# A change to a kernel

A Trainium2 kernel in Tile. Each change is traced through the code before it is run; then its result is given, and at the end why.

## The inputs

From the reference program:

~~~python
D_MODEL = 1024
BATCH = 1
SEQ = 512
DEPTH = 1
DEC_BATCH = 8
DEC_SEQ = 8
PAST_LEN = 4096
PAGE_SIZE = 128
CHUNK = 128
GM_WIDTH = D_MODEL
GM_GROUPS = 8
GM_GROUP_DIM = GM_WIDTH // GM_GROUPS
RET_HEADS = 8
RET_DK = D_MODEL // RET_HEADS
RET_DV = 2 * RET_DK
RET_QK = RET_HEADS * RET_DK
RET_V = RET_HEADS * RET_DV
D_FF = 2816
N_MOD = 9
EPS = 1e-6
ROPE_BASE = 10000.0
IN_SIZES = (GM_WIDTH, GM_WIDTH, RET_QK, RET_QK, RET_V, RET_V, D_MODEL, D_MODEL)
IN_COLS = sum(IN_SIZES)
SPLIT_POINTS = tuple(int(s) for s in np.cumsum(IN_SIZES)[:-1])
kernel_name = "hybrid_gmlp_retention_macaron_adaln_step"
_drawn_inputs = setup_inputs
def setup_inputs(seed: int = 0) -> dict:
    key = jax.random.key(seed)
    ks = jax.random.split(key, 32)
    f32 = jnp.float32
    def nrm(k, shape, scale):
        return jax.random.normal(k, shape, f32) * scale
    def gain(k, shape):
        return 1.0 + 0.02 * jax.random.normal(k, shape, f32)
    return {
        "x_prompt": nrm(ks[0], (BATCH, SEQ, D_MODEL), 1.0),
        "x_sample": nrm(ks[1], (DEC_BATCH, DEC_SEQ, D_MODEL), 1.0),
        "state_ret": nrm(ks[2], (DEPTH, DEC_BATCH, RET_HEADS, RET_DK, RET_DV), 0.5),
        "c_prompt": nrm(ks[3], (BATCH, D_MODEL), 1.0),
        "c_sample": nrm(ks[4], (DEC_BATCH, D_MODEL), 1.0),
        "w_ada": nrm(ks[5], (DEPTH, D_MODEL, N_MOD * D_MODEL), 0.5 * D_MODEL ** -0.5),
        "b_ada": nrm(ks[6], (DEPTH, N_MOD * D_MODEL), 0.01),
        "n1_g": gain(ks[7], (DEPTH, D_MODEL)),
        "w1_gate": nrm(ks[8], (DEPTH, D_MODEL, D_FF), D_MODEL ** -0.5),
        "w1_up": nrm(ks[9], (DEPTH, D_MODEL, D_FF), D_MODEL ** -0.5),
        "w1_down": nrm(ks[10], (DEPTH, D_FF, D_MODEL), D_FF ** -0.5),
        "nm_g": gain(ks[11], (DEPTH, D_MODEL)),
        "w_in": nrm(ks[12], (DEPTH, D_MODEL, IN_COLS), D_MODEL ** -0.5),
        "gm_ln_g": gain(ks[13], (DEPTH, GM_WIDTH)),
        "gm_ln_b": nrm(ks[14], (DEPTH, GM_WIDTH), 0.01),
        "gm_ws": nrm(ks[15], (DEPTH, GM_GROUPS, CHUNK, CHUNK), CHUNK ** -0.5),
        "gm_bs": gain(ks[16], (DEPTH, GM_GROUPS, CHUNK)),
        "w_a": nrm(ks[17], (DEPTH, GM_WIDTH, D_MODEL), GM_WIDTH ** -0.5),
        "w_b": nrm(ks[18], (DEPTH, RET_V, D_MODEL), RET_V ** -0.5),
        "w_o": nrm(ks[19], (DEPTH, D_MODEL, D_MODEL), D_MODEL ** -0.5),
        "n2_g": gain(ks[20], (DEPTH, D_MODEL)),
        "w2_gate": nrm(ks[21], (DEPTH, D_MODEL, D_FF), D_MODEL ** -0.5),
        "w2_up": nrm(ks[22], (DEPTH, D_MODEL, D_FF), D_MODEL ** -0.5),
        "w2_down": nrm(ks[23], (DEPTH, D_FF, D_MODEL), D_FF ** -0.5),
        "final_g": gain(ks[24], (D_MODEL,)),
    }
def setup_inputs(seed=0):
    import zlib
    import numpy as np
    out = dict(_drawn_inputs(seed))
    spreads = {}
    factors = {'n1_g': 8.0,
     'gm_ln_g': 20.668,
     'gm_ln_b': 43.274,
     'gm_bs': 172.276,
     'n2_g': 23.904,
     'final_g': 23.395,
     'w_b': 3.228}
    for name, (base, spread) in spreads.items():
        noise = np.random.default_rng([zlib.crc32(name.encode()), seed]).standard_normal(out[name].shape)
        drawn = base * np.exp(spread * noise) if base else spread * noise
        out[name] = __import__('jax').numpy.asarray(drawn.astype(out[name].dtype))
    for name, factor in factors.items():
        out[name] = (out[name] * factor).astype(out[name].dtype)
    return out
~~~

## The kernel

This version passes the check below. Parts that the changes do not touch are left out, as marked.

~~~python
from contextlib import ExitStack
import concourse.bass as bass
import concourse.tile as tile
from concourse import bass_utils, mybir
from concourse.masks import make_identity
from concourse._compat import with_exitstack
F32 = mybir.dt.float32
F32R = mybir.dt.float32r
AF = mybir.ActivationFunctionType
ALU = mybir.AluOpType
PSUM = bass.MemoryType.PSUM
DRAM = bass.MemoryType.DRAM
P = 128
D = 1024
KC = D // P
NP = 512
NB = 8
LS = 8
NS = NB * LS
T = NP + NS
# ... lines 21 to 23 left out
HEADS = 8
DV = 256
# ... lines 26 to 33 left out
HALF = (slice(0, H), slice(H, T))
# ... lines 35 to 73 left out
def layer_kernel(ctx: ExitStack, tc: tile.TileContext, a):
    nc = tc.nc
    PE, DVE, ACT, POOL = nc.tensor, nc.vector, nc.scalar, nc.gpsimd
# ... lines 77 to 83 left out
    def nm(s):
        count[0] += 1
        return f"{s}_{count[0]}"
# ... lines 87 to 92 left out
    def slot(shape, dt=F32):
        turn[1] += 1
        if now["slu"] and turn[1] % (NSLOT + NSLOT2) < NSLOT2:
            return now["slu"].tile(shape, dt, tag="c", name=nm("c"), bufs=NSLOT2)
        return now["sl"].tile(shape, dt, tag="c", name=nm("c"), bufs=now["slots"])
# ... lines 98 to 102 left out
        return pp.tile([P, 512], F32, tag="ps", name=nm("ps"), bufs=8)
# ... lines 104 to 122 left out
    def split_w(raw, eng=None):
        hi, lo = high_low(list(raw.shape[1:]))
        ACT.copy(out=hi, in_=raw)
        (eng or DVE).tensor_tensor(out=lo, in0=raw, in1=hi.bitcast(F32), op=ALU.subtract)
        return hi, lo
    def load_w(src, k0, kc, c0, cols, eng=None):
        return split_w(load_raw(src, k0, kc, c0, cols), eng)
    def split(hi, lo, src):
        ACT.copy(out=hi, in_=src)
        DVE.tensor_tensor(out=lo, in0=src, in1=hi.bitcast(F32), op=ALU.subtract)
    def run(order, steps):
        traced = nc.cur_bb.bb.instructions
        first = traced[-1]
        for s in order.split():
            steps.pop(s)()
# ... lines 138 to 157 left out
    def start(gen, delay=0.0):
        side.append([gen, delay])
        return gen
    def tick(us):
        for s in list(side):
            s[1] -= us
            while s in side and s[1] <= 0:
                try:
                    s[1] += next(s[0])
                except StopIteration:
                    side.remove(s)
    def finish(*gens):
        for s in list(side):
            if not gens or s[0] in gens:
                for _ in s[0]:
# ... lines 173 to 186 left out
    def ada_tile(shape=(P, 2, 512)):
        return adas.tile(list(shape), F32, tag="ada", name=nm("ada"), bufs=2)
# ... lines 189 to 194 left out
    POOL.memset(ones, 1.0)
    onesr = cst.tile([P, P], F32R, name="onesr")
    POOL.tensor_copy(out=onesr, in_=ones)
    epsT = cst.tile([P, 1], F32, name="epsT")
    POOL.memset(epsT, EPS)
# ... lines 200 to 202 left out
    POOL.memset(cs, 0.0)
    xtok = {}
    ss = cst.tile([P, 2, NT], F32, name="ss")
    POOL.memset(ss, 1.0)
    for i in range(2):
        for n in range(NT):
            rows = P if n < 4 else NS
            t = first.tile([rows, 512], F32, name=nm("xt"))
# ... lines 211 to 217 left out
    DVE.tensor_copy(out=cs[:, :, 0:9], in_=psc[:, 0:72].rearrange("p (k c) -> p k c", c=9))
# ... lines 219 to 223 left out
    def ada_copy(ps):
        M = now["M"]()
        ACT.copy(out=M, in_=ps)
# ... lines 227 to 238 left out
        DVE.tensor_tensor(out=dst, in0=t if len(dst.shape) == 3 else t.rearrange("p (m j) c -> p m j c", m=2),
                          in1=bias, op=ALU.add)
    def ada_end(ps, dst, bias):
        M = ada_copy(ps)
        yield 4.0
        ada_add(ada_turn(M), dst, bias)
    def ada_strip(s, pause=0.0):
        ps = bank()
        for kk in range(2):
            ws = [now["ada"]() for _ in range(2)]
            for i, w in enumerate(ws):
                k0 = 4 * kk + 2 * i
# ... lines 251 to 254 left out
            yield pause
            for g in range(4):
                ada_mm(ps, 4 * kk + g, ws[g // 2][:, g % 2, :])
        yield from ada_end(
            ps, mT[:, 4 * s:4 * s + 4, :], vec[:, 4 * s:4 * s + 4].unsqueeze(2).broadcast_to([P, 4, 9])
        )
        yield pause
    class First:
        def __init__(self, p):
            self.p, self.ws = p, []
            for k in range(KC):
# ... lines 266 to 273 left out
                self.ws.append(w)
        def mm(self):
            self.ps = bank()
            for k in range(KC):
                ada_mm(self.ps, k, self.ws[k])
        def copy(self):
            self.M = ada_copy(self.ps)
# ... lines 281 to 292 left out
    def ada_rest(strips, pause):
        for s in strips:
            yield from ada_strip(s, pause)
# ... lines 296 to 305 left out
        DVE.tensor_scalar(out=t, in0=mT[:, idx * 8:(idx + 1) * 8, :], scalar1=f, scalar2=None, op0=ALU.mult)
        return t
    def bl(ap):
        return ap.rearrange("p (b l) -> p b l", l=LS)
    def bc(ap):
        return ap.unsqueeze(2).broadcast_to([P, NB, LS])
    class Norm:
        def __init__(self, eng=POOL):
            self.eng, self.all = eng, None
            self.n, self.t, self.ps, self.r, self.u = [0, 0], ([], []), {}, {}, {}
        def square(self, x, h):
# ... lines 317 to 321 left out
            self.t[h].append(t)
            ACT.activation(out=t, in_=x[:, HALF[h]], func=AF.Square)
        def sum(self, h):
            t = self.t[h].pop(0)
# ... lines 326 to 341 left out
        def q(self, i, h):
# ... lines 343 to 346 left out
            elif i == 1:
# ... lines 348 to 351 left out
    def resid(x, ps, c, h, g):
# ... lines 353 to 357 left out
        if h == 1:
            u = tp.tile([P, NS], F32, tag="s", name=nm("s"), bufs=3)
            DVE.tensor_tensor(out=bl(u), in0=bl(ps[:, w:H]), in1=bc(g[:, c, 1:9]), op=ALU.mult)
            return lambda: POOL.tensor_tensor(out=x[:, NP:T], in0=x[:, NP:T], in1=u, op=ALU.add)
# ... lines 362 to 365 left out
    def proj(w, X, h, kc=KC, c0=0, ks=None, ps=None):
        ps = bank() if ps is None else ps
        wh, wl = w
        for k in ks or range(kc):
            xh, xl = X[k]
            for z, (s, m) in enumerate(((wh, xh), (wh, xl), (wl, xh))):
# ... lines 372 to 384 left out
    def memo(f):
        kept = []
        def get():
            if not kept:
                kept.append(f())
# ... lines 390 to 397 left out
    class Operands:
# ... lines 399 to 401 left out
        def x(self, p, r, cl):
            n = cl.stop - cl.start
            DVE.tensor_tensor(
                out=self.hb[:, 2 * p:2 * p + 2, cl], in0=x2(p)[:, :, cl],
                in1=r.unsqueeze(1).broadcast_to([P, 2, n]), op=ALU.mult,
            )
        def b(self, c, cl):
            t = self.hb[:, c, cl]
# ... lines 410 to 412 left out
        def s(self, p):
            c0, c1 = 2 * p, 2 * p + 2
            u4 = self.hb[:, c0:c1, NP:T].rearrange("p c (b l) -> p c b l", l=LS)
            s0 = self.sh * 8
            for m, op in ((self.g[:, c0:c1, 1:9], ALU.mult), (mT[:, s0 + c0:s0 + c1, 1:9], ALU.add)):
                DVE.tensor_tensor(out=u4, in0=u4, in1=m.unsqueeze(3).broadcast_to([P, 2, NB, LS]), op=op)
        def blocks(self, j):
            hb = self.hb
            return tuple(hb[:, c:c + 2, cl] for c in (2 * j, 4 + 2 * j) for cl in HALF)
# ... lines 422 to 426 left out
        def hi(self, name, j):
# ... lines 428 to 430 left out
            else:
                ACT.copy(out=hi, in_=src)
# ... lines 433 to 471 left out
    def norm_steps(st, n, O, h):
# ... lines 473 to 476 left out
        for p in range(4):
            st[f"x{p}{h}"] = lambda p=p: O.x(p, n.r[h], HALF[h])
            for c in range(2):
                if h:
                    st[f"b{p}{c}"] = lambda p=p, c=c: O.b(2 * p + c, slice(H, NP))
# ... lines 482 to 502 left out
    def prod(ps, w, x, fresh):
        (wh, wl), (xh, xl) = w, x
        for j in range(4):
            for z, (s, m) in enumerate(((wh, xh), (wh, xl), (wl, xh))):
# ... lines 507 to 510 left out
        tick(cost(4))
    def snap(ps, t=None):
        if t is None:
            t = now["sn"].tile([P, H], F32, tag="sn", name=nm("sn"), bufs=3)
        ACT.copy(out=t, in_=ps[:, :H])
        return t
    class Weights:
        def put_hi(self, names, src, neg=False):
# ... lines 519 to 521 left out
            else:
                ACT.copy(out=hl[:, 0], in_=src)
            self.hl[names] = hl, src, neg
        def put_lo(self, names):
# ... lines 526 to 532 left out
            for i, m in enumerate(names):
# ... lines 534 to 539 left out
        def finish_hi(self):
            self.G = slot([P, T], F32R), slot([P, T], F32R)
            ACT.copy(out=self.G[0], in_=self.g)
# ... lines 543 to 546 left out
    class Plain(Weights):
        def __init__(self, cols, n):
            self.cols, self.n, self.g, self.w, self.hl, self.raw = cols, n, None, {}, {}, []
            for z in range(2):
# ... lines 551 to 553 left out
                self.raw.append(t.rearrange("p m k c -> p m (k c)"))
# ... lines 555 to 562 left out
        def h0a(self):
            self.A = [bank() for _ in range(2)]
            for ps, w in zip(self.A, ("n11", "n21")):
                prod(ps, self.w[w], op("N11"), True)
        def snaps(self):
            self.s = [snap(ps, half() if self.n and i else None) for i, ps in enumerate(self.A)]
        def h1a(self):
            self.D = [bank() for _ in range(2)]
# ... lines 571 to 595 left out
    class Pair(Weights):
        def __init__(self, cols):
            self.cols, self.w, self.hl = cols, {}, {}
            self.p, self.q = (raw4([2, 4, P]) for _ in range(2))
# ... lines 600 to 704 left out
    def behind():
        while held:
            held.pop(0)()
    def stream(p, begun=False):
# ... lines 709 to 722 left out
        held.append(p.p4)
    class Down:
# ... lines 725 to 730 left out
        def hi(self, c):
            self.load(c)
            hl = self.home(c, [P, 2, self.n, P])
            ACT.copy(out=hl[:, 0], in_=self.raw[c])
# ... lines 735 to 747 left out
    def ffn(xs, wg, wu, wd, gate, p, home, last_down):
        ends = [sum(GROUPS[:i + 1]) for i in range(len(GROUPS))]
        G = [p[0].G, p[1].G]
        for i in range(2, FC + 1):
# ... lines 752 to 765 left out
            if i > 2:
                p[i - 1].p4()
                G.append(p[i - 1].G)
# ... lines 769 to 782 left out
            elif i in ends:
                for c, h in PLAIN:
                    resid_all(xs[c], proj(W[c], G, h, kc=n), c, h, gate())
                    tick(cost(n))
# ... lines 787 to 797 left out
    parts.append(First(2))
    pairs[1] = Plain(cols(w1, 1), 1)
    parts.append(First(3))
    pairs[2] = Pair(cols(w1, 2))
    junk = ada_tile()
    for i in range(2):
        for n in range(NT):
            m = P if n < 4 else NS
# ... lines 806 to 810 left out
    def turn_x(c):
# ... lines 812 to 816 left out
        PE.transpose(
            psS[:, c * NS:(c + 1) * NS], in_=xtok[4, c // 4][:, (c % 4) * P:(c % 4 + 1) * P],
            identity=ident[0:NS, 0:NS],
# ... lines 820 to 823 left out
    def diagonals():
        for n in range(NT):
            m = P if n < 4 else NS
            dg.append(half(w=P))
# ... lines 828 to 830 left out
    def rows():
        psR.extend(bank() for _ in range(2))
        for n in range(NT):
            m = P if n < 4 else NS
# ... lines 835 to 837 left out
    def rows_out():
        ACT.copy(out=rowr[:, 0:NP], in_=psR[0])
        ACT.copy(out=rowr[:, NP:T], in_=psR[1][:, 0:NS])
# ... lines 841 to 861 left out
    steps["dg"], steps["rw"], steps["rr"] = diagonals, rows, rows_out
    steps["xS"] = lambda: DVE.tensor_copy(
        out=xall[:, :, NP:T], in_=psS[:, 0:KC * NS].rearrange("p (c t) -> p c t", c=KC))
    for p in range(4):
        steps[f"mm{p}"], steps[f"M{p}"], steps[f"tr{p}"], steps[f"m{p}"] = (
            parts[p].mm, parts[p].copy, parts[p].turn, parts[p].add)
        steps[f"xr{p}"] = lambda p=p: O1().x(p, rowr, slice(0, T))
        for c in range(2):
            steps[f"b{p}{c}"] = lambda p=p, c=c: O1().b(2 * p + c, slice(0, NP))
# ... lines 871 to 881 left out
    win = a["w_in"][0]
    U0, V0, Q0, K0, RV0, RG0, GA0, GB0 = 0, 1024, 2048, 3072, 4096, 6144, 8192, 9216
    def two(c0, c1=None):
        return (win, c0), (win, c0 + P if c1 is None else c1)
# ... lines 886 to 894 left out
    class Kept:
        def __init__(self, func=None, dst=None):
            self.func, self.dst, self.t, self.left = func, dst, {}, [2, 2]
        def __getitem__(self, i):
            if i not in self.t:
                stream_slots()
                self.t[i] = slot([P, T])
# ... lines 902 to 904 left out
        def post(self, i, h, src):
            if self.func:
                ACT.activation(out=self.out(i, h), in_=src, func=self.func)
            elif src.tensor is not self[i].tensor:
                ACT.copy(out=self.out(i, h), in_=src)
            self.left[i] -= 1
            if not self.left[i]:
                POOL.dma_start(out=self.dst(i), in_=self[i])
    qkd = dr.tile([P, 2 * HEADS, T], F32, name="qkd")
    rgd = dr.tile([P, 2 * HEADS, T], F32, name="rgd")
# ... lines 915 to 918 left out
    def qk(hd):
        return two(Q0 + hd * P, K0 + hd * P), Kept(None, lambda i: qkd[:, 2 * hd + i])
    def rg(hd):
        return two(RG0 + hd * DV), Kept(AF.Silu, lambda i: rgd[:, 2 * hd + i])
# ... lines 923 to 928 left out
    def last_down1(W, product):
        finish(rest)
        gate, g, ps, rest_of = gate1m(), a2(), {}, {}
# ... lines 932 to 945 left out
        for n in ("Gh0", "Gl0", "Gh1", "Gl1"):
            ends.pop(n)
# ... lines 948 to 959 left out
        for h in range(2):
            norm_steps(steps, n2, O, h)
            def q2(h=h):
                n2.q(2, h)
                POOL.dma_start(out=rowd[:, HALF[h]], in_=n2.r[h])
# ... lines 965 to 970 left out
    xx = pool(xxreg, "xx", "right")
    XT = [xx.tile([P, 2, 2, T], F32R, tag="x", name=nm("xx"), bufs=4) for _ in range(KC // 2)]
    X.extend((XT[c // 2][:, 0, c % 2], XT[c // 2][:, 1, c % 2]) for c in range(KC))
    def operands_of_values():
        g = a2()
        row = slot([P, T])
        POOL.dma_start(out=row, in_=rowd)
        come = []
        for c in range(KC + 1):
            if c < KC:
                come.append(slot([P, T]))
                POOL.dma_start(out=come[c], in_=x1d[:, c])
            yield 6.0
            if c == 0:
                yield 14.0
                continue
            c, t = c - 1, come[c - 1]
            DVE.tensor_tensor(out=t, in0=t, in1=row, op=ALU.mult)
            yield 2.0
            ACT.activation(
                out=t[:, 0:NP], in_=t[:, 0:NP], func=AF.Identity, scale=g[:, c, 0:1], bias=mT[:, 24 + c, 0:1]
            )
            for m, op in ((g[:, c, 1:9], ALU.mult), (mT[:, 24 + c, 1:9], ALU.add)):
                DVE.tensor_tensor(out=bl(t[:, NP:T]), in0=bl(t[:, NP:T]), in1=bc(m), op=op)
            yield 4.0
            ACT.copy(out=X[c][0], in_=t)
            yield 4.0
            DVE.tensor_tensor(out=X[c][1], in0=t, in1=X[c][0].bitcast(F32), op=ALU.subtract)
            yield 6.0
    start(operands_of_values(), 4.0)
    start(ada_rest(range(10, 18), 8.0), 9.0)
    for w in (
        [qk(hd) for hd in range(1, HEADS)] + [rg(hd) for hd in range(2, HEADS)]
        + [gb(c) for c in range(0, KC, 2)] + [ga(c) for c in range(0, KC, 2)]
    ):
        stream(pair2(w))
    finish()
    accd = dr.tile([P, KC, T], F32, name="accd")
    lg = [1.0 - 2.0 ** (-5 - i) for i in range(HEADS)]
    rts, tks = [], {}
    def mix_pools():
        behind()
        ffn1.close()
        places.close()
        now["wraw"] = None
        now["sl"], now["slots"] = pool(tok_pools, "slt"), NSLOT
        rt = pool(st, "rt", "right")
        rope, qdS = rt.tile([P, 2, T], F32, name="rope"), rt.tile([P, 2, 160], F32, name="qdS")
        nc.sync.dma_start(out=rope, in_=a["rope"])
        POOL.memset(qdS, 0.0)
        selI = rt.tile([P, 2, NS], F32, name="selI")
        nc.sync.dma_start(out=selI, in_=a["selI"])
        rts.extend((rt, selI))
        tks["rope"], tks["qdS"] = rope, qdS
        for n, shape in (("stats", [P, NT, 2, 6]), ("mv", [P, NT, 2]), ("var", [P, NT]), ("rs", [P, NT]), ("t5", [P, NT])):
            tks[n] = rt.tile(shape, F32, name=n)
        POOL.memset(tks["mv"], 1.0)
        tks["hs"] = hs = rt.tile([P, KC, P], F32R, name="hs")
        for i in range(KC // 2):
            for z in range(2):
                POOL.tensor_copy(
                    out=hs[:, 2 * i:2 * i + 2, z * NS:(z + 1) * NS], in_=XT[i][:, z, :, NP:T].bitcast(F32)
                )
    def fetch(hd):
        t = [slot([P, T]) for _ in range(4)]
        for i in range(4):
            nc.sync.dma_start(out=t[i], in_=qkd[:, 2 * hd + i] if i < 2 else rgd[:, 2 * hd + i - 2])
        return t
    def rotary(x):
        rope, y = tks["rope"], slot([P, T])
        DVE.tensor_tensor(out=y[0:64], in0=x[64:128], in1=rope[64:128, 1], op=ALU.mult)
# ... lines 1042 to 1055 stand in the diff
        rv = []
        for n in range(4):
            ps = bank()
            i = 0
            for kk in range(KC):
                wh, wl = (w[:, kk % 4, :] for w in wv[kk // 4])
                xh, xl = (x[:, n * P:(n + 1) * P] for x in X[kk])
                for s, m in ((xh, wh), (xl, wh), (xh, wl)):
                    PE.matmul(ps[:, :DV], lhsT=s, rhs=m, start=i == 0, stop=i == 23)
                    i += 1
            if n % 2 == 0:
                rv.append(slot([P, 2, DV]))
            ACT.copy(out=rv[n // 2][:, n % 2, :], in_=ps[:, :DV])
            tick(24 * 0.109)
        rvs = rts[0].tile([P, DV], F32, tag="rvs", name=nm("rvs"), bufs=2)
        ps = bank()
        i = 0
        for kk in range(KC):
            for w in wv[kk // 4]:
                PE.matmul(ps[:, :DV], lhsT=tks["hs"][:, kk, :], rhs=w[:, kk % 4, :], start=i == 0, stop=i == 15)
                i += 1
        sw = half()
        ACT.copy(out=sw[0:NS, :DV], in_=ps[NS:P, :DV])
        ACT.copy(out=sw[NS:P, :DV], in_=ps[0:NS, :DV])
        DVE.tensor_tensor(out=rvs, in0=ps[:, :DV], in1=sw[:, :DV], op=ALU.add)
        tick(16 * 0.109)
        return rv, rvs
    def core(hd, q, k, rg, rv, rvs, OB):
        rt, selI = rts
        qdS = tks["qdS"]
        hc, S0 = tks["states"]
        ps = bank()
        for n in range(4):
            cl = slice(n * P, (n + 1) * P)
            PE.matmul(ps[:, cl], lhsT=k[:, cl], rhs=q[:, cl], start=True, stop=True)
        sc = slot([P, 4, P])
        DVE.tensor_tensor(
            out=sc, in0=ps.rearrange("p (n t) -> p n t", n=4),
            in1=hc[:, 0:P].unsqueeze(1).broadcast_to([P, 4, P]), op=ALU.mult,
        )
        ps = bank()
        PE.matmul(ps[0:NS, 0:NS], lhsT=k[:, NP:T], rhs=q[:, NP:T], start=True, stop=True)
        scs = rt.tile([NS, NS], F32, tag="scs", name=nm("scs"), bufs=2)
        DVE.tensor_tensor(out=scs, in0=ps[0:NS, 0:NS], in1=hc[0:NS, P:P + NS], op=ALU.mult)
        qd = slot([P, T])
        POOL.tensor_tensor(
            out=qd[:, 0:NP].rearrange("p (n t) -> p n t", n=4), in0=q[:, 0:NP].rearrange("p (n t) -> p n t", n=4),
            in1=hc[:, 192:320].unsqueeze(1).broadcast_to([P, 4, P]), op=ALU.mult,
        )
        POOL.tensor_tensor(
            out=qdS.rearrange("p g (b x) -> p g b x", x=40)[:, :, :, 0:LS],
            in0=q[:, NP:T].rearrange("p (g b l) -> p g b l", g=2, l=LS),
            in1=hc[:, 320:328].unsqueeze(1).unsqueeze(1).broadcast_to([P, 2, 4, LS]), op=ALU.mult,
        )
        ps = bank()
        for n in range(4):
            cl = slice(n * P, (n + 1) * P)
            PE.transpose(ps[:, cl], in_=k[:, cl], identity=ident)
        kd = slot([P, 4, P])
        ACT.activation(out=kd.rearrange("p n d -> p (n d)"), in_=ps, func=AF.Copy, scale=hc[:, 328:329])
        k2 = half(w=2 * P).rearrange("p (g z t) -> p g z t", g=2, z=4)
        POOL.tensor_copy(
            out=k2[:, :, 0:2], in_=k[:, NP:T].rearrange("p (z t) -> p z t", z=2).unsqueeze(1).broadcast_to([P, 2, 2, 32])
        )
        POOL.tensor_copy(
            out=k2[:, :, 2:4], in_=k[:, NP:T].rearrange("p (g t) -> p g t", g=2).unsqueeze(2).broadcast_to([P, 2, 2, 32])
        )
        ps = bank()
        for g in range(2):
            PE.transpose(ps[:, g * P:(g + 1) * P], in_=k2[:, g].rearrange("p z t -> p (z t)"), identity=ident)
        kx = half(F32R, 2 * P)
        ACT.activation(out=kx, in_=ps[:, 0:2 * P], func=AF.Copy, scale=hc[:, 329:330])
        vx = slot([P, 2, DV], F32R)
        ACT.copy(out=vx, in_=rvs.unsqueeze(1).broadcast_to([P, 2, DV]))
        for g in range(2):
            zk, zv = slice(64 + 32 * g, 96 + 32 * g), slice(96 - 32 * g, 128 - 32 * g)
            c = kx[zk, g * P:(g + 1) * P]
            DVE.scalar_tensor_tensor(
                out=c, in0=ps[zk, g * P:(g + 1) * P], scalar=hc[zk, 329:330], in1=c.bitcast(F32),
                op0=ALU.mult, op1=ALU.subtract,
            )
            DVE.tensor_tensor(out=vx[zv, g], in0=rvs[zk], in1=vx[zk, g].bitcast(F32), op=ALU.subtract)
        km = [slot([P, 4, P], F32R) for _ in range(2)]
        for g in range(2):
            POOL.tensor_tensor(
                out=km[g], in0=kx[:, g * P:(g + 1) * P].bitcast(F32).unsqueeze(1).broadcast_to([P, 4, P]),
                in1=hc[:, 330 + 4 * g:334 + 4 * g].unsqueeze(2).broadcast_to([P, 4, P]), op=ALU.mult,
            )
        yield 4.0
        S = []
        for n in range(4):
            ps = bank()
            PE.matmul(ps[:, :DV], lhsT=kd[:, n, :], rhs=rv[n // 2][:, n % 2, :], start=True, stop=True)
# ... lines 1149 to 1151 left out
            else:
                DVE.scalar_tensor_tensor(
                    out=t, in0=S[-1], scalar=lg[hd] ** P, in1=ps[:, :DV], op0=ALU.mult, op1=ALU.add
                )
            S.append(t)
        POOL.dma_start(out=a["ret_state_prompt"][0, 0, hd], in_=S[3])
        yield 4.0
# ... lines 1159 to 1162 left out
                PE.matmul(
                    pi[32 * z:32 * z + 32, 0:P], lhsT=qdS[:, g, 32 * bb:32 * bb + 32],
                    rhs=S0[2 * g + bb // 2][:, bb % 2, e * P:(e + 1) * P], start=bb == 0, stop=bb == 3,
                    tile_position=(0, 32 * z),
                )
        oi = half(w=P)
        ACT.copy(out=oi, in_=pi[:, 0:P])
        yield 2.0
        o = [slot([P, T]) for _ in range(2)]
        sq = [slot([P, T]) for _ in range(2)]
        for e in range(2):
            ps = bank()
            ins = [PE.matmul(ps[:, 0:NS], lhsT=rvs[0:NS, e * P:(e + 1) * P], rhs=scs, start=True, stop=False,
                             skip_group_check=True)]
            ins.append(PE.matmul(ps[:, 0:NS], lhsT=oi, rhs=selI[:, e, :], start=False, stop=True, skip_group_check=True))
            in_order(ins)
            ACT.copy(out=o[e][:, NP:T], in_=ps[:, 0:NS])
            ps = bank()
            ins = []
            for n in range(4):
                cl = slice(n * P, (n + 1) * P)
                ins.append(PE.matmul(
                    ps[:, cl], lhsT=rv[n // 2][:, n % 2, e * P:(e + 1) * P], rhs=sc[:, n, :],
                    start=n == 0, stop=n == 0, skip_group_check=True,
                ))
            for n in range(1, 4):
                cl = slice(n * P, (n + 1) * P)
                ins.append(PE.matmul(
                    ps[:, cl], lhsT=S[n - 1][:, e * P:(e + 1) * P], rhs=qd[:, cl],
                    start=False, stop=True, skip_group_check=True,
                ))
            in_order(ins)
            ACT.copy(out=o[e][:, 0:NP], in_=ps)
            ACT.activation(out=sq[e], in_=o[e], func=AF.Square)
            yield 2.0
        DVE.tensor_tensor(out=sq[0], in0=sq[0], in1=sq[1], op=ALU.add)
        sqr = [slot([P, T], F32R) for _ in range(2)]
        split(sqr[0], sqr[1], sq[0])
        yield 4.0
        for _ in range(2):
            OB.append((slot([P, T], F32R), slot([P, T], F32R)))
        ps = [bank() for _ in range(2)]
        for h in range(2):
            for e in range(2):
                PE.matmul(ps[h][:, :H], lhsT=onesr, rhs=sqr[e][:, HALF[h]], start=e == 0, stop=e == 1)
        r = tp.tile([P, T], F32, tag="all", name=nm("r"), bufs=1)
        u = slot([P, T])
        for h in range(2):
            ACT.activation(
                out=r[:, HALF[h]], in_=ps[h][:, :H], func=AF.Abs_reciprocal_sqrt, scale=1.0 / DV, bias=epsT
            )
        for j in range(4):
            p2 = bank()
            for i in range(2):
                PE.matmul(
                    p2[:, i * DV:(i + 1) * DV], lhsT=km[j // 2][:, j % 2 * 2 + i, :], rhs=vx[:, j // 2], start=True, stop=True
                )
            s2 = S0[j].rearrange("p b e -> p (b e)")
            DVE.scalar_tensor_tensor(out=s2, in0=s2, scalar=lg[hd] ** LS, in1=p2, op0=ALU.mult, op1=ALU.add)
            POOL.dma_start(
                out=a["ret_state_sample"][0, 2 * j:2 * j + 2, hd].rearrange("b d e -> d b e"), in_=S0[j]
            )
        yield 2.0
        DVE.scalar_tensor_tensor(out=u, in0=r, scalar=-0.5 / DV, in1=r, op0=ALU.mult, op1=ALU.mult)
        for h in range(2):
            DVE.scalar_tensor_tensor(
                out=u[:, HALF[h]], in0=ps[h][:, :H], scalar=DV * EPS, in1=u[:, HALF[h]], op0=ALU.add, op1=ALU.mult
            )
        DVE.scalar_tensor_tensor(out=r, in0=u, scalar=1.5, in1=r, op0=ALU.add, op1=ALU.mult)
        for e in range(2):
# ... lines 1233 to 1240 stand in the diff
        n = 8 // kc
        wb = load_w(a["w_b"][0], 2 * hds[0], kc, j * n * P, n * P)
        OB = [x for hd in hds for x in OBs[hd]]
        for c in range(n):
            t = slot([P, T])
            for h in range(2):
                ps = proj(wb, OB, h, kc=kc, c0=c * P)
                ACT.copy(out=t[:, HALF[h]], in_=ps[:, :H])
                tick(cost(kc))
            dst = accd[:, n * j + c, :]
            if hds[0] == 0:
                POOL.dma_start(out=dst, in_=t)
            else:
                POOL.dma_start(out=dst, in_=t, accum_op=ALU.add)
    v = {}
    vd = dr.tile([P, 2, NT, 512], F32, name="vd")
# ... lines 1257 to 1289 stand in the diff
            m = P if n < 4 else NS
            DVE.bn_aggr(out=mv[0:m, n, :], in_=tks["stats"][0:m, n])
        DVE.tensor_scalar(out=var, in0=mv[:, :, 1], scalar1=EPS, scalar2=None, op0=ALU.add)
        DVE.tensor_scalar(
            out=t5.bitcast(I32), in0=var.bitcast(I32), scalar1=1, scalar2=None, op0=ALU.logical_shift_right
        )
        DVE.tensor_scalar(
            out=rs.bitcast(I32), in0=t5.bitcast(I32), scalar1=-1.0, scalar2=float(0x5F3759DF),
            op0=ALU.mult, op1=ALU.add,
        )
        for _ in range(4):
            yield 1.5
            DVE.scalar_tensor_tensor(out=t5, in0=rs, scalar=-0.5, in1=rs, op0=ALU.mult, op1=ALU.mult)
            DVE.tensor_tensor(out=t5, in0=t5, in1=var, op=ALU.mult)
            DVE.scalar_tensor_tensor(out=rs, in0=t5, scalar=1.5, in1=rs, op0=ALU.add, op1=ALU.mult)
        for i in range(2):
            lng, lnb = slot([P, 512]), slot([P, 512])
            cl = slice(i * 512, (i + 1) * 512)
            nc.sync.dma_start(out=lng, in_=a["gm_ln_g"][0, cl].partition_broadcast(P))
            nc.sync.dma_start(out=lnb, in_=a["gm_ln_b"][0, cl].partition_broadcast(P))
            yield 4.0
            for n in range(NT):
                m = P if n < 4 else NS
                t = v[n, i]
                DVE.scalar_tensor_tensor(
                    out=t, in0=t, scalar=mv[0:m, n, 0:1], in1=lng[0:m], op0=ALU.subtract, op1=ALU.mult
                )
                DVE.scalar_tensor_tensor(
                    out=t, in0=t, scalar=rs[0:m, n:n + 1], in1=lnb[0:m], op0=ALU.mult, op1=ALU.add
                )
                POOL.dma_start(out=vd[0:m, i, n], in_=t)
                if n == 4:
                    POOL.dma_start(out=vout[:, cl], in_=t)
                yield 2.5
    def gate_u(g):
        wu = load_w(win, 0, KC, U0 + g * P, P)
        t = slot([P, T])
        for h in range(2):
            ps = proj(wu, X, h)
            ACT.activation(out=t[:, HALF[h]], in_=ps[:, :H], func=AF.Gelu_apprx_tanh)
# ... lines 1330 to 1378 stand in the diff
        for g in range(4 * i, 4 * i + 4):
            DVE.tensor_tensor(
                out=wd8[:, g, :].rearrange("p (b l) -> p b l", l=LS),
# ... lines 1382 to 1387 stand in the diff
    def mix(g):
        gs = slice(g % 4 * P, (g % 4 + 1) * P)
        w, b = wm[g // 4][:, g % 4], bs[g // 4][:, g % 4]
        ps = bank()
        for n in range(4):
            PE.matmul(ps[:, n * P:(n + 1) * P], lhsT=v[n, g // 4][:, gs], rhs=w, start=True, stop=True)
        p2 = bank()
        PE.matmul(p2[:, 0:NS], lhsT=v[4, g // 4][:, gs], rhs=wd8[:, g, :], start=True, stop=True)
        t = slot([P, T])
        DVE.tensor_tensor(
            out=t[:, 0:NP].rearrange("p (n t) -> p n t", n=4), in0=ps.rearrange("p (n t) -> p n t", n=4),
            in1=b.unsqueeze(1).broadcast_to([P, 4, P]), op=ALU.add,
        )
        DVE.tensor_tensor(
# ... lines 1402 to 1416 stand in the diff
            fetch_u(g + 2)
        tick(2.0)
        if g == 3:
            finish(prev)
            st.close()
            now["slu"] = pool(tok_pools, "slu")
        if g in (5, 6):
            out_b((HEADS - 1,), g - 5)
    sa, acc = [], []
    def gates_of(c):
        t = [slot([P, T]) for _ in range(3)]
        for d, src in zip(t, (gad, gbd, accd)):
            nc.sync.dma_start(out=d, in_=src[:, c])
        POOL.tensor_tensor(out=t[2], in0=t[2], in1=t[1], op=ALU.mult)
        sa.append(t[0])
        acc.append(t[2])
    gates_of(0)
    gates_of(1)
    now["xa"] = xx
    XT = [nine("xa", [P, 2, 2, T]) for _ in range(KC // 2)]
    X = [(XT[k // 2][:, 0, k % 2], XT[k // 2][:, 1, k % 2]) for k in range(KC)]
    xt2 = []
    def home_o(c, shape):
        if c < 2:
            return whl(shape[1:])
        if c < 5:
            return nine("xs1", shape)
        return home_wd(c, shape) if c < 7 else hb_pool.tile(shape, F32R, tag="wo", name=nm("wo"), bufs=1)
    Wo = Down(a["w_o"][0], 0, KC, home_o)
    late = []
    def merge(c, h):
        t = sa[c][:, HALF[h]]
        DVE.tensor_tensor(out=t, in0=t, in1=acc[c][:, HALF[h]], op=ALU.add)
        split(X[c][0][:, HALF[h]], X[c][1][:, HALF[h]], t)
    for pr in ([0], [1], [2], [3], [4], [5], [6, 7]):
        W = {c: load_w(a["w_a"][0], 0, KC, c * P, P) for c in pr}
        if len(pr) == 2:
            Wo[0]
            Wo[1]
        for h in range(2):
            for c in pr:
                ps = proj(W[c], OA, h)
                t = sa[c][:, HALF[h]]
                DVE.tensor_tensor(out=t, in0=ps[:, :H], in1=t, op=ALU.mult)
                if len(pr) == 2:
                    merge(c, h)
                tick(cost(KC))
        if len(pr) == 1:
            late.append(pr[0])
        while len(late) > (2 if pr[0] < 4 else 0):
            c = late.pop(0)
            for h in range(2):
                merge(c, h)
        for c in pr:
            if c + 2 < KC:
                gates_of(c + 2)
    def x2(p):
        return xt2[p]
    finish()
    now["slu"] = None
    tok_pools.close()
    ffn2, st = ExitStack(), ExitStack()
    hreg, greg = ExitStack(), ExitStack()
    xp = pool(st, "xp2", "right")
    for p in range(KC // 2):
        xt2.append(xp.tile([P, 2, T], F32, tag="x", name=nm("x2"), bufs=4))
        nc.sync.dma_start(out=xt2[p], in_=x1d[:, 2 * p:2 * p + 2, :])
    xs = [xt2[c // 2][:, c % 2] for c in range(KC)]
    now["xs1"], now["sn"], now["whs"] = pool(ffn2, "xs1"), pool(ffn2, "sn"), pool(ffn2, "whs")
    now["wraw"] = pool(ffn2, "raw")
# ... lines 1487 to 1519 left out
    def tok_part(n, cs):
        m = P if n < 4 else NS
# ... lines 1522 to 1527 left out
    def tok_end(n):
        m = P if n < 4 else NS
        cl = slice(n * P, n * P + m)
        ps = bank()
        PE.matmul(ps[0:m, 0:2], lhsT=n4.all[:, cl], rhs=ones[:, 0:2], start=True, stop=True)
# ... lines 1533 to 1535 left out
        DVE.scalar_tensor_tensor(out=t, in0=r, scalar=-0.5 / D, in1=r, op0=ALU.mult, op1=ALU.mult)
        DVE.scalar_tensor_tensor(out=t, in0=ps[0:m, 0:1], scalar=D * EPS, in1=t, op0=ALU.add, op1=ALU.mult)
        DVE.scalar_tensor_tensor(out=r, in0=t, scalar=1.5, in1=r, op0=ALU.add, op1=ALU.mult)
        dst = a["y_prompt"][0, cl] if n < 4 else a["y_sample"].rearrange("b l d -> (b l) d")
# ... lines 1540 to 1547 left out
    def early_tokens():
        for n in range(2):
            tok_part(n, range(KC))
            tok_end(n)
            yield 0.0
# ... lines 1553 to 1561 left out
    def last_down2(W, product):
        warm(AF.Abs_reciprocal_sqrt)
        ahead = {(0, 0): 2, (0, 1): 3, (1, 0): 6, (1, 1): 7, (2, 1): 4, (3, 1): 5}
        for c, h in LAST:
# ... lines 1566 to 1569 left out
            tick(cost(W.n))
# ... lines 1571 to 1581 left out
_OUTS = [
    ("y_prompt", (1, NP, D)),
    ("y_sample", (NB, LS, D)),
    ("ret_state_prompt", (1, 1, HEADS, P, DV)),
    ("ret_state_sample", (1, NB, HEADS, P, DV)),
    ("gmlp_v_sample", (1, NB, LS, D)),
]
_PLAIN = ["x_prompt", "x_sample", "state_ret", "w_ada", "w1_gate", "w1_up", "w1_down",
          "w_in", "gm_ln_g", "gm_ln_b", "gm_bs", "w_a", "w_b", "w_o", "w2_gate", "w2_up", "w2_down"]
def shape_constants():
# ... lines 1592 to 1594 left out
    pos = np.concatenate([np.arange(NP), np.tile(4096 + np.arange(LS), NB)]).astype(f32)
# ... lines 1596 to 1599 left out
    hconst = np.zeros((HEADS, P, 338), f32)
    i = np.arange(P)
    j = np.arange(NS)
    scale = P ** -0.5
    for h in range(HEADS):
        g = 1.0 - 2.0 ** (-5 - h)
        d = i[None, :] - i[:, None]
        hconst[h, :, 0:P] = np.where(d >= 0, g ** np.maximum(d, 0), 0.0) * scale
        d = j[None, :] - j[:, None]
        same = (j[None, :] // LS) == (j[:, None] // LS)
        hconst[h, 0:NS, P:P + NS] = np.where((d >= 0) & same, g ** np.maximum(d, 0), 0.0) * scale
        hconst[h, :, 192:320] = (g ** (i + 1.0))[None, :]
        hconst[h, :, 320:328] = (g ** (np.arange(LS) + 1.0))[None, :]
        hconst[h, :, 328] = g ** (P - 1.0 - i) * scale
        hconst[h, :, 329] = g ** (LS - 1.0 - i % LS) * scale
        for b in range(NB):
            z = np.array([1, 0, 1, 1] if b < 4 else [0, 1, 1, 1])[i // 32]
            hconst[h, :, 330 + b] = z * ((i % 32) // LS == b % 4)
    gmc = np.zeros((P, P + NS), f32)
    gmc[:, 0:P] = i[None, :] >= i[:, None]
    gmc[0:NS, P:] = same & (j[None, :] >= j[:, None])
    selI = np.zeros((P, 2, NS), f32)
    for r in range(P):
        selI[r, (r // 32) % 2, 32 * (r // 64) + r % 32] = 1.0
    return {"selI": selI, "rope": rope, "hconst": hconst, "gmc": gmc}
def arrays_of(inputs):
# ... lines 1626 to 1629 left out
    arrays["gm_wsT"] = np.ascontiguousarray(np.asarray(inputs["gm_ws"])[0].transpose(2, 0, 1))
# ... lines 1631 to 1633 left out
def kernel(**inputs):
# ... lines 1635 to 1648 left out
    return tuple(r.results[0][f"out_{name}_dram"] for name, _ in _OUTS)
~~~

## The check

Each version is built for the chip and then run in the instruction-level simulator with its race detector on. The run must end, and the outputs must be finite and agree with the reference within bounds. A version can fail by a data race, a semaphore race, a deadlock, NaN or inf, wrong values, a read of memory that it has not written, or a refusal by the build. The simulator fills memory that was never written with NaN and refuses most reads of bytes that still belong to an earlier tile. Tile gives a tile its slot at its first write; tiles of one tag take their slots in the order in which the code first writes them, while other ready work may be reordered; a deadlock over slots is found when the kernel is built.

## Change 1, to the kernel above

~~~diff
--- before.py
+++ after.py
@@ -1042,14 +1042,14 @@
         DVE.tensor_tensor(out=y[64:128], in0=x[0:64], in1=rope[0:64, 1], op=ALU.mult)
         DVE.tensor_tensor(out=x, in0=x, in1=rope[:, 0], op=ALU.mult)
         POOL.tensor_tensor(out=x, in0=x, in1=y, op=ALU.add)
-    def states(hd, queue):
+    def states(hd):
         rt = rts[0]
         hc = rt.tile([P, 338], F32, tag="hc", name=nm("hc"), bufs=2)
-        queue.dma_start(out=hc, in_=a["hconst"][hd])
+        nc.sync.dma_start(out=hc, in_=a["hconst"][hd])
         S0 = []
         for j in range(4):
             t = rt.tile([P, 2, DV], F32, tag="S0", name=nm("S0"), bufs=4)
-            queue.dma_start(out=t, in_=a["state_ret"][0, 2 * j:2 * j + 2, hd].rearrange("b d e -> d b e"))
+            nc.sync.dma_start(out=t, in_=a["state_ret"][0, 2 * j:2 * j + 2, hd].rearrange("b d e -> d b e"))
             S0.append(t)
         tks["states"] = hc, S0
     def values_of(hd, wv):
@@ -1233,8 +1233,6 @@
             POOL.tensor_tensor(out=o[e], in0=o[e], in1=rg[e], op=ALU.mult)
             DVE.tensor_tensor(out=o[e], in0=o[e], in1=r, op=ALU.mult)
             split(OB[e][0], OB[e][1], o[e])
-        if hd + 1 < HEADS:
-            states(hd + 1, nc.scalar)
         yield 0.0
     def out_b(hds, j):
         kc = 2 * len(hds)
@@ -1257,33 +1255,36 @@
     ud = dr.tile([P, KC, T], F32, name="ud")
     vout = a["gmlp_v_sample"][0].rearrange("b l d -> (b l) d")
     I32 = mybir.dt.int32
-    def values(i):
-        ws = [load_w(win, 2 * kk, 2, V0 + i * 512, 512) for kk in range(4)]
+    def values(i, z):
+        ws = [load_w(win, 4 * kk, 4, V0 + i * 512 + z * 256, 256) for kk in range(2)]
+        cl = slice(z * 256, (z + 1) * 256)
         for n in range(NT):
             ps = bank()
             for kx in range(KC):
-                w = ws[kx // 2]
+                w = ws[kx // 4]
                 if n < 4:
                     xh, xl = (x[:, n * P:(n + 1) * P] for x in X[kx])
                     terms = ((xh, w[0]), (xl, w[0]), (xh, w[1]))
                 else:
                     terms = ((tks["hs"][:, kx, :], w[0]), (tks["hs"][:, kx, :], w[1]))
-                for z, (s, m) in enumerate(terms):
+                for y, (s, m) in enumerate(terms):
                     PE.matmul(
-                        ps, lhsT=s, rhs=m[:, kx % 2, :], start=kx == 0 and z == 0,
-                        stop=kx == KC - 1 and z == len(terms) - 1,
+                        ps[:, :256], lhsT=s, rhs=m[:, kx % 4, :], start=kx == 0 and y == 0,
+                        stop=kx == KC - 1 and y == len(terms) - 1,
                     )
             m = P if n < 4 else NS
-            t = slot([m, 512])
+            if z == 0:
+                v[n, i] = slot([m, 512])
+            t = v[n, i][:, cl]
             if n < 4:
-                ACT.activation(out=t, in_=ps, func=AF.Gelu_apprx_tanh)
+                ACT.activation(out=t, in_=ps[:, :256], func=AF.Gelu_apprx_tanh)
             else:
-                ACT.copy(out=t, in_=ps[NS:P])
-                DVE.tensor_tensor(out=t, in0=ps[0:NS], in1=t, op=ALU.add)
+                ACT.copy(out=t, in_=ps[NS:P, :256])
+                DVE.tensor_tensor(out=t, in0=ps[0:NS, :256], in1=t, op=ALU.add)
                 ACT.activation(out=t, in_=t, func=AF.Gelu_apprx_tanh)
-            v[n, i] = t
-            DVE.bn_stats(out=tks["stats"][0:m, n, i, :], in_=t)
-            tick(24 * 0.216)
+            if z:
+                DVE.bn_stats(out=tks["stats"][0:m, n, i, :], in_=v[n, i])
+            tick((24 if n < 4 else 16) * 0.109)
     def layer_norm():
         mv, var, rs, t5 = (tks[n] for n in ("mv", "var", "rs", "t5"))
         for n in range(NT):
@@ -1330,49 +1331,61 @@
             tick(cost(KC))
         POOL.dma_start(out=ud[:, g], in_=t)
     mix_pools()
-    states(0, nc.sync)
-    coming, prev, OBs = fetch(0), None, []
+    states(0)
+    rows, prev, OBs = {0: fetch(0)}, None, []
+    def beside(hd):
+        if hd < 2:
+            yield lambda: values(hd, 0)
+            yield lambda: values(hd, 1)
+        elif hd % 2 == 0:
+            for j in range(4):
+                yield lambda: out_b((hd - 2, hd - 1), j)
+        elif hd < HEADS - 1:
+            for g in range(2 * hd - 6, 2 * hd - 2):
+                yield lambda: gate_u(g)
     for hd in range(HEADS):
-        mine = coming
         wv = [load_w(win, 4 * i, 4, RV0 + hd * DV, DV) for i in range(2)]
-        coming = hd + 1 < HEADS and fetch(hd + 1)
         if hd:
-            for x in mine[:2]:
-                rotary(x)
+            states(hd)
         rv, rvs = values_of(hd, wv)
         if hd == 0:
-            for x in mine[:2]:
+            for x in rows[0][:2]:
                 rotary(x)
-        else:
+        OBs.append([])
+        q, k, *gates = rows.pop(hd)
+        prev = core(hd, q, k, gates, rv, rvs, OBs[hd])
+        start(prev, 0.5)
+        if hd == 2:
+            start(layer_norm(), 1.0)
+        work = list(beside(hd))
+        for i, f in enumerate(work):
+            f()
+            if i == 0 and hd + 1 < HEADS:
+                rows[hd + 1] = fetch(hd + 1)
+            if i == len(work) - 2 and i:
+                for x in rows[hd + 1][:2]:
+                    rotary(x)
+        if len(work) == 2:
+            for x in rows[hd + 1][:2]:
+                rotary(x)
+        if hd + 1 < HEADS:
             finish(prev)
-        OBs.append([])
-        prev = core(hd, mine[0], mine[1], mine[2:], rv, rvs, OBs[hd])
-        start(prev, 0.5)
-        if hd < 2:
-            values(hd)
-            if hd:
-                start(layer_norm(), 1.0)
-        elif hd % 2 == 0:
-            for j in range(4):
-                out_b((hd - 2, hd - 1), j)
-        elif hd < 6:
-            for g in range(2 * hd - 6, 2 * hd - 2):
-                gate_u(g)
+        if hd == HEADS - 2:
+            gmc = slot([P, P + NS])
+            nc.sync.dma_start(out=gmc, in_=a["gmc"])
+            wm, bs = ([slot([P, 4, P]) for _ in range(2)] for _ in range(2))
+            ws8, wd8 = slot([NS, 8, LS]), slot([NS, 8, NS])
+            for b in range(NB):
+                nc.sync.dma_start(out=ws8[b * LS:(b + 1) * LS], in_=a["gm_wsT"][0:LS, :, 0:LS])
+            for i in range(2):
+                nc.sync.dma_start(out=wm[i], in_=a["gm_wsT"][:, 4 * i:4 * i + 4])
+                nc.sync.dma_start(out=bs[i], in_=a["gm_bs"][0, 4 * i:4 * i + 4].partition_broadcast(P))
     VT = [xx.tile([P, 4, T], F32, tag="x", name=nm("v"), bufs=4) for _ in range(3)]
     for i in range(2):
         for n in range(NT):
             m, z = P if n < 4 else NS, NT * i + n
             v[n, i] = VT[z // 4][0:m, z % 4, 0:512]
             nc.sync.dma_start(out=v[n, i], in_=vd[0:m, i, n])
-    gmc = slot([P, P + NS])
-    nc.sync.dma_start(out=gmc, in_=a["gmc"])
-    wm, bs = ([slot([P, 4, P]) for _ in range(2)] for _ in range(2))
-    ws8, wd8 = slot([NS, 8, LS]), slot([NS, 8, NS])
-    for b in range(NB):
-        nc.sync.dma_start(out=ws8[b * LS:(b + 1) * LS], in_=a["gm_wsT"][0:LS, :, 0:LS])
-    for i in range(2):
-        nc.sync.dma_start(out=wm[i], in_=a["gm_wsT"][:, 4 * i:4 * i + 4])
-        nc.sync.dma_start(out=bs[i], in_=a["gm_bs"][0, 4 * i:4 * i + 4].partition_broadcast(P))
     us, OA = {}, []
     def masks(i):
         DVE.tensor_tensor(out=wm[i], in0=wm[i], in1=gmc[:, 0:P].unsqueeze(1).broadcast_to([P, 4, P]), op=ALU.mult)
@@ -1382,6 +1395,8 @@
                 in0=ws8[:, g, :].unsqueeze(1).broadcast_to([NS, NB, LS]),
                 in1=gmc[0:NS, P:P + NS].rearrange("p (b l) -> p b l", l=LS), op=ALU.mult,
             )
+    masks(0)
+    masks(1)
     def fetch_u(g):
         us[g] = slot([P, T])
         nc.sync.dma_start(out=us[g], in_=ud[:, g])
@@ -1402,15 +1417,13 @@
             out=bl(t[:, NP:T]), in0=bl(p2[:, 0:NS]),
             in1=b[:, 0:LS].unsqueeze(1).broadcast_to([P, NB, LS]), op=ALU.add,
         )
-        POOL.tensor_tensor(out=t, in0=t, in1=us[g], op=ALU.mult)
+        (POOL if g % 2 else DVE).tensor_tensor(out=t, in0=t, in1=us[g], op=ALU.mult)
         OA.append((slot([P, T], F32R), slot([P, T], F32R)))
         split(OA[-1][0], OA[-1][1], t)
     fetch_u(0)
     fetch_u(1)
     out_b((HEADS - 2,), 0)
-    masks(0)
     out_b((HEADS - 2,), 1)
-    masks(1)
     for g in range(8):
         mix(g)
         if g + 2 < 8:
~~~

### Trace

1. The hunks, in order.
 - `states(hd)` loses its queue argument. `hc` (tag "hc", bufs 2) and `S0` (tag "S0", bufs 4) now load through `nc.sync`.
 - `core` no longer calls `states(hd + 1, ...)` near its end.
 - `values(i, z)` handles half of a 512-column strip: weights are `[4, 256]`, PSUM is `ps[:, :256]`, and `v[n, i]` is filled in two halves with `bn_stats` after the second.
 - The head loop is rebuilt around `rows`, `beside(hd)` and `work = list(beside(hd))`. Fetches, `rotary` and `finish(prev)` move, and `layer_norm` starts at head 2.
 - The `gmc`, `wm`, `bs`, `ws8`, `wd8` loads move to the end of head 6. The `masks` calls move before `fetch_u`.
 - In `mix` the product with `us[g]` alternates between POOL and DVE.

2. `states`. Does a new `S0` overwrite states still in use? `finish(prev)` runs at the end of heads 0 to 6, so every reader of head hd's four `S0` tiles is traced before `states(hd + 1)` writes their successors. With bufs 4 the new loads wait for those releases. `core` begins by reading `tks["states"]`, but `start` only stores the generator. Its first `next` comes from a later tick, after `states(hd)` of the same head. The next rebind follows `finish(prev)`, so it cannot be mistaken for this one. Closed.

3. `values`, first trip i=0, z=0, n=0. The weights are `load_w(win, 4 * kk, 4, ..., 256)` for kk 0 and 1. kx=0 uses `ws[0]` row 0, kx=3 row 3, kx=4 `ws[1]` row 0, kx=7 row 3: all eight chunks once. The raw size is 4*256 = 1024 elements, equal to the former 2*512. `ps[:, :256]` takes 1 KiB of a 2 KiB bank. `start` falls on kx=0, y=0 only, `stop` on the last term, and each bank holds one group.
 For n=4 the terms number 2, so the last y is 1. ACT reads `ps[NS:P, :256]`, and DVE adds `ps[0:NS, :256]` to `t`, with only one PSUM input. `cl` takes 0:256 and then 256:512 of `v[n, i]`. `bn_stats` reads all 512 columns only at z=1, when both halves are written. The inner loop variable is renamed y, so the parameter z survives. Nothing is wrong here.

4. The name `rows`. It was a function; `steps["dg"], steps["rw"], steps["rr"] = diagonals, rows, rows_out` stored that object before the rebind to a dictionary, so the stored step is unaffected.

5. Rotation counts. `rows[0][:2]` are rotated after `values_of(0)`. For heads 0 and 1, work has length 2: i=0 fetches the next head, the inner test `i == len(work) - 2 and i` is 0 and false, and the `len(work) == 2` branch rotates once. For heads 2 to 6, work has length 4: i=0 fetches and i=2 rotates once. Head 7 has empty work and needs no fetch. Each q and k is rotated exactly once, before its `core`.

6. What does each entry of `work` call? The generator holds
 `for j in range(4): yield lambda: out_b((hd - 2, hd - 1), j)`
 and `for g in range(2 * hd - 6, 2 * hd - 2): yield lambda: gate_u(g)`.
 The lambdas take no default argument, unlike `lambda p=p` elsewhere in this file. They read j or g from the generator's frame when called. If the generator were advanced lazily, f() would see the current j. The code instead does `work = list(beside(hd))`, which exhausts the generator before the first `f()`.
 - Head 2: after `list`, j is 3. The four calls are all `out_b((0, 1), 3)`.
 - Head 3: g ran over 0, 1, 2, 3 and rests at 3. The four calls are all `gate_u(3)`.
 - Head 4: `out_b((2, 3), 3)` four times.
 - Head 5: g ran 4 to 7, so `gate_u(7)` four times.
 - Head 6: `out_b((4, 5), 3)` four times.
 Heads 0 and 1 are spared, as `values(hd, 0)` and `values(hd, 1)` carry constants.

7. Who writes the bytes of `ud`? `gate_u` ends in `POOL.dma_start(out=ud[:, g], in_=t)`. Only `ud[:, 3]` and `ud[:, 7]` are written. Then `fetch_u(0)` does `nc.sync.dma_start(out=us[g], in_=ud[:, g])` with g=0. No printed line has written that chunk, and the old inline loop which wrote 0 to 3 is removed. `ud[:, 1]`, 2, 4, 5 and 6 are the same.

8. `accd`. With two heads kc = 4 and n = 8 // 4 = 2, so j=3 writes `accd[:, 6]` and `accd[:, 7]` only. At head 2 the plain write happens four times; heads 4 and 6 then accumulate each contribution four times. Chunks 0 to 5 get no initial write. `out_b((HEADS - 2,), 0)` has kc = 2, n = 4 and dst `accd[:, 0]` to 3, with `accum_op=ALU.add`. By the Trainium skill's page on DMA, an accumulate reads its destination before writing it, so this too reads unwritten DRAM. Chunks 6 and 7 would additionally be wrong sums.

9. Can the build stop first? The moved constants take seven slots of tag "c" before head 7, and `wd8` is first written only in `masks`. NSLOT and the release totals stand in omitted lines, so no slot cycle can be shown. Repeated `gate_u` and `out_b` calls allocate as often as the intended ones, and Tile orders their overlapping DRAM writes.

10. `layer_norm` starts at head 2, after all of `v` and the stats are traced. `finish(prev)` ends only the core. Its pauses come to about 1 + 6 + 2*(4 + 12.5) = 40 us of ticks, which heads 2 to 7 supply, since each `values_of` alone ticks 4*24*0.109 + 16*0.109, about 12. So `vd` is written before its reload.

11. `masks` now runs before `fetch_u`, after the loads of `wm`, `gmc` and `ws8`. Its readers in `mix` come later. The DVE product in `mix` reads SBUF only, legal on that engine.

12. Weighing. The late-bound j and g are certain on every schedule. The first consequence met is a read of never-written DRAM: `ud[:, 0]` by `fetch_u(0)`, closely followed by the accumulate onto `accd[:, 0]`. The NaN filling would spread into the outputs afterwards, so E is the nearest rival label for the same cause. Wrong sums in chunks 6 and 7 are secondary. The forecast is a failure by reading memory never written.

Verdict before the run: it reads memory that it has not written, or goes out of bounds (chance of passing: 3 in 100).

### Result

The version produced NaN or inf.

~~~text
NonfiniteError: ud_8310 has 73728 nan elements, 100%
~~~

## Trying a fix

Steps 6 and 7 found it: `ud_8310` is `ud`, and 73728 is 128 × 576, one whole `[P, T]` chunk, consistent with `fetch_u(0)` reading unwritten `ud[:, 0]`. The same slip hits `out_b` and `accd` (step 8). Each lambda must bind its own `g` or `j`.

~~~diff
--- before.py
+++ after.py
@@ -1340,8 +1340,8 @@
         elif hd % 2 == 0:
             for j in range(4):
-                yield lambda: out_b((hd - 2, hd - 1), j)
+                yield lambda j=j: out_b((hd - 2, hd - 1), j)
         elif hd < HEADS - 1:
             for g in range(2 * hd - 6, 2 * hd - 2):
-                yield lambda: gate_u(g)
+                yield lambda g=g: gate_u(g)
     for hd in range(HEADS):
         wv = [load_w(win, 4 * i, 4, RV0 + hd * DV, DV) for i in range(2)]
~~~

Defaults fix each index at its yield, so heads 3 and 5 write all eight chunks of `ud`, and heads 2, 4 and 6 cover all eight chunks of `accd`, plain first, then accumulating. `hd` belongs to one generator call and needs no binding. The slot requests keep their number and sizes, and the failing version already passed the build. The remaining risk is a wrong value or a race that the early stop hid. Chance of passing: 88 in 100.

The patched version passed the check.

The run confirms the late binding of `g`: with it bound, `ud` no longer holds NaN. It was not run on a chip, and the `lambda j=j` line, which mends the `accd` chunks, was not tested alone. The patch cures the fault, adds no order and gives up nothing of the change. The other two lambdas carry constants, so no other printed place in `beside` needs mending.

## Why change 1 failed

The deciding rule is Python's late binding of closures, visible in the code: a lambda reads the generator's variable when called, and `list` has by then run the generator to its end. The NaN filling is the checker's. Before the change the loops called `gate_u(g)` and `out_b(...)` inline, at the current value. A chip (not run) would be harmed too, by whatever the unwritten DRAM held.

The trace in hindsight. The cause was reached, in steps 6 and 7, but the failure surfaced as NaN found in `ud`, not under the verdict's label of a read of unwritten memory. Step 12 ranked the unwritten read above NaN and looked for NaN in the outputs; the message reports it in `ud` itself.

Step 9 is false in "take seven slots of tag "c" before head 7": `wd8` is first written in `masks`, after the loop, so six are. It also rested on left-out lines for NSLOT; the patched version, which was built, settles that no slot cycle arises.

Step 10 miscounts in resting "heads 2 to 7 supply" on `values_of` alone: `values_of` of head 2 precedes the start of `layer_norm`, so in head 2 that call supplies nothing to it. The `values_of` calls of heads 3 to 7 give 5 * 12.2, about 61 us, still above 40.

The `accd` fault of step 8 follows from the code, though no run showed it by itself; the patched version does not have it.

To carry over. When inline loop calls become lambdas, check whether the loop variable moves on before each lambda is called, as it does when `list(...)` runs the generator that yields them to its end; if so, bind the value at the lambda, as `lambda g=g` does. Then list which chunks of each DRAM tile are actually written before the first fetch or accumulate reads them.
